# A change to a kernel

A Trainium2 kernel in raw Bass. Each change is traced through the code before it is run; then its result is given, and at the end why.

## The inputs

From the reference program:

~~~python
D_MODEL = 1024
BATCH = 1
SEQ = 256
DEPTH = 1
GRID_W = 64
CTX_LEN = 256
NORM_EPS = 1e-6
N_MOD = 6
NA_HEADS = 16
NA_HEAD_DIM = 64
NA_WIDTH = NA_HEADS * NA_HEAD_DIM
NA_KH = 8
NA_KW = 16
ROPE_BASE = 10000.0
SSD_WIDTH = 2 * D_MODEL
SSD_HEAD_DIM = 64
SSD_HEADS = SSD_WIDTH // SSD_HEAD_DIM
SSD_GROUPS = 4
SSD_STATE = 128
SSD_CONV = 5
SSD_CHUNK = 128
SSD_XBC = SSD_WIDTH + 2 * SSD_GROUPS * SSD_STATE
N_EXPERTS = 16
EXPERT_FF = 2048
EC_CAPACITY_FACTOR = 2
IN_COLS = 3 * NA_WIDTH + SSD_WIDTH + SSD_XBC + 2 * SSD_HEADS + 2 * D_MODEL
DEPTH_2 = 2
HEAD_DIM = 64
A_HEADS = 4
A_VDIM = 2 * HEAD_DIM
B_HEADS = 8
B_BRANCHES = ((128, 1), (512, 4), (2048, 16))
B_BLOCK = 128
C_HEADS = 16
C_Q_RANK = 384
C_KV_RANK = 256
C_NOPE = 64
C_ROPE = 32
C_VDIM = 64
C_SCALE = (C_NOPE + C_ROPE) ** -0.5
IDX_HEADS = 8
IDX_DIM = 64
IDX_ROPE = 32
TOPK_MAX = 256
Q_BLOCK = 128
D_FF = 4 * D_MODEL
PLE_DIM = 256
ROPE_THETA = 10000.0
EPS = 1e-6
N_EVEN = (DEPTH_2 + 1) // 2
F32 = jnp.float32
def setup_inputs(seed=0):
    out = dict(first_inputs(seed))
    for name, value in second_inputs(seed + 1).items():
        if name != "x":
            out[name + "_2"] = value
    return out
def setup_inputs(seed=0):
    import zlib
    import numpy as np
    out = dict(_drawn_inputs(seed))
    spreads = {}
    factors = {'norm_post_ffn': 3.268,
     'na_rpb': 7.136,
     'ssd_d_skip': 4.442,
     'g_cq_2': 2.743,
     'g_ckv_2': 5.435}
    for name, (base, spread) in spreads.items():
        noise = np.random.default_rng([zlib.crc32(name.encode()), seed]).standard_normal(out[name].shape)
        drawn = base * np.exp(spread * noise) if base else spread * noise
        out[name] = jnp.asarray(drawn.astype(out[name].dtype))
    for name, factor in factors.items():
        out[name] = (out[name] * factor).astype(out[name].dtype)
    return out
~~~

## The kernel

This version passes the check below. Parts that the changes do not touch are left out, as marked.

~~~python
from contextlib import ExitStack
import numpy as np
import concourse.bass as bass
from concourse import mybir
F32 = mybir.dt.float32
F32R = mybir.dt.float32r
ALU = mybir.AluOpType
ACT = mybir.ActivationFunctionType
AX = mybir.AxisListType
P = 128
L = 256
TT = L // P
D = 1024
KT = D // P
EPS = 1e-6
NEG = -1e30
# ... lines 17 to 24 left out
NE, FF, CAP = 16, 2048, 32
# ... lines 26 to 33 left out
ADA_FIRST, ADA_SET = 4, 4
# ... lines 35 to 97 left out
def layouts(v):
# ... lines 99 to 127 left out
    bias = np.where(ok[None], a["na_rpb"][0][:, dr, dc], f(NEG)).astype(f)
# ... lines 129 to 163 left out
def build(nc, d, out):
    es = ExitStack()
    with es:
        def sb(name, shape, dt=F32):
            return es.enter_context(nc.sbuf_tensor(name, shape, dt))
        def sem(name):
            return es.enter_context(nc.semaphore(name))
# ... lines 171 to 189 left out
        router = sb("router", [P, KT, NE])
# ... lines 191 to 197 left out
        small = sb("small", [P, 64])
        epsc = sb("epsc", [P, 1])
        bank = [es.enter_context(nc.psum_tensor(f"bank{i}", [P, 512], F32)) for i in range(8)]
# ... lines 201 to 208 left out
        ident, ones = cm("ident"), cm("ones")
# ... lines 210 to 231 left out
        dve_step, act_step, pool_step = sem("dve_step"), sem("act_step"), sem("pool_step")
        grow_in, grow_loaded = sem("grow_in"), sem("grow_loaded")
# ... lines 234 to 238 left out
        post_squared, post_gained, post_std, x_done, norm_std, norm_done, turn_ready, hn_made = (sem(n) for n in (
# ... lines 240 to 247 left out
            def link(ins):
                counts[id(s)] = counts.get(id(s), 0) + 1
                ins.then_inc(s, 1)
                eng.wait_ge(s, counts[id(s)])
# ... lines 252 to 407 left out
        def feat_groups(pe, name, blocks, rows, t0, t1, first, n_groups, ready=None):
# ... lines 409 to 482 left out
        MERGE, EXPERTS, ATTENTION, MLP, PLE, LATENT = range(6)
        POSTED, NORMED = [0, 1, 2, 3, 5, 6], [0, 1, 2, 4, 5]
        x_halves = [[xres[:, t, 512 * h:512 * h + 512] for h in range(2)] for t in range(TT)]
        hn = work[:, 0:KT * L].rearrange("p (k l) -> p k l", k=KT)
        xnm = work[:, KT * L:KT * L + TT * D].rearrange("p (t n) -> p t n", t=TT)
# ... lines 488 to 490 left out
        def root_of_rows(act, halves, junk, c, done, squared=None, first=0):
            link = stepper(act, act_step)
            for h, (ready, n, src) in enumerate(halves):
# ... lines 494 to 500 left out
                if h == 0:
                    link(act.activation(small[:, c + 2:c + 3], small[:, c:c + 1], ACT.Identity, bias=epsc[:, :], scale=1.0 / D))
            act.activation(small[:, c + 3:c + 4], small[:, c + 1:c + 2], ACT.Sqrt, bias=small[:, c + 2:c + 3], scale=1.0 / D).then_inc(done, 1)
        def norm_act(act, end, t):
            root_of_rows(act, [(x_done, 4 * end + 2 * t + h + 1, x_halves[t][h]) for h in range(2)],
                         [xnm[:, t, 512 * h:512 * h + 512] for h in range(2)], 48 + 8 * t, norm_std)
        def norm_dve(dve, end, t):
# ... lines 508 to 510 left out
            dve.wait_ge(norm_std, 2 * NORMED.index(end) + t + 1)
            link(dve.reciprocal(small[:, c:c + 1], small[:, c - 1:c]))
            for h in range(2):
                dve.tensor_scalar(xnm[:, t, 512 * h:512 * h + 512], x_halves[t][h], small[:, c:c + 1], None, ALU.mult).then_inc(norm_done, 1)
# ... lines 515 to 523 left out
                    wait_turned(pe, end, 3 + k // 4)
            return ready
        def wait_turned(pe, end, n):
# ... lines 527 to 533 stand in the diff
                    pe.wait_ge(x_done, 4 * end + 2 * t + j + 1)
                    src = xres[:, t, :]
                for k in range(4):
                    last = pe.transpose(turn_bank(end, t, j)[:, k * P:(k + 1) * P], src[:, (4 * j + k) * P:(4 * j + k + 1) * P], ident)
                last.then_inc(turn_ready, 1)
        def turned_tile(dve, end, t, mul=None, parts=False, lower=None):
            link = stepper(dve, dve_step)
            lower = hn_lo if lower is None else lower
            for j in range(2):
                dve.wait_ge(turn_ready, 4 * end + 2 * t + j + 1)
                dst = hn[:, 4 * j:4 * j + 4, t * P:(t + 1) * P]
                src = turn_bank(end, t, j)[:, :].rearrange("p (k q) -> p k q", k=4)
                if mul is None and parts:
                    hi, lo = (x[:, 4 * j:4 * j + 4, t * P:(t + 1) * P] for x in (hn_hi, gate_lo))
                    link(dve.tensor_copy(hi, src))
                    dve.tensor_tensor(lo, src, hi, ALU.subtract).then_inc(hn_made, 1)
# ... lines 550 to 581 left out
        def gained(dve, end, tmp, t, h):
            dve.wait_ge(post_squared, 4 * POSTED.index(end) + 2 * t + h + 1)
            dve.tensor_tensor(tmp[:, 2 * t + h, :], bank[4 + 2 * t + h][:, :], grow[:, 512 * h:512 * h + 512], ALU.mult).then_inc(post_gained, 1)
        def residual(dve, end, tmp, t):
            link = stepper(dve, dve_step)
            c = 36 + 8 * t
            dve.wait_ge(post_std, 2 * POSTED.index(end) + t + 1)
            link(dve.reciprocal(small[:, c:c + 1], small[:, c - 1:c]))
            dve.wait_ge(post_gained, 4 * POSTED.index(end) + 2 * t + 2)
            for h in range(2):
                x = x_halves[t][h]
                dve.scalar_tensor_tensor(x, tmp[:, 2 * t + h, :], small[:, c:c + 1], x, ALU.mult, ALU.add).then_inc(x_done, 1)
        def close_dve(dve, end, tmp, mul=None, parts=False, together=False, before_last=None):
# ... lines 595 to 629 left out
        whole_made, upper_made = sem("whole_made"), sem("upper_made")
        x_taken, ctx_taken, x_made, ctx_made = sem("x_taken"), sem("ctx_taken"), sem("x_made"), sem("ctx_made")
        mul1_ready, first_halves = sem("mul1_ready"), sem("first_halves")
        def first_root(act, i):
            act.wait_ge(sq_done, 2 * i + 2)
            act.activation(small[:, 8 + 2 * i:10 + 2 * i], small[:, 2 * i:2 * i + 2], ACT.Sqrt, bias=epsc[:, :], scale=1.0 / D).then_inc(std_done, 1)
        def first_norm(dve, i, src, xn):
# ... lines 637 to 639 left out
            for t in range(TT):
                dve.tensor_scalar(xn[:, t, :], src[:, t, :], small[:, 16 + 2 * i + t:17 + 2 * i + t], None, ALU.mult).then_inc(xn_done, 1)
# ... lines 642 to 647 left out
        def upper_rows(act, i, k):
            act.activation(hT_hi[:, k, i * L:(i + 1) * L], (xT, cT)[i][:, k, :], ACT.Identity,
                           bias=(mod, modc)[i][:, k:k + 1], scale=mul1[:, i, k:k + 1]).then_inc(upper_made, 1)
        def whole_rows(dve, i, k):
            dve.tensor_scalar((x_whole, c_whole)[i][:, k, :], (xT, cT)[i][:, k, :], mul1[:, i, k:k + 1],
                              (mod, modc)[i][:, k:k + 1], ALU.mult, ALU.add).then_inc(whole_made, 1)
        def lower_rows(eng, i, k, made):
            eng.wait_ge(whole_made, KT * i + k + 1)
            eng.wait_ge(upper_made, KT * i + k + 1)
            eng.tensor_tensor(hT_lo[:, k, i * L:(i + 1) * L], (x_whole, c_whole)[i][:, k, :], hT_hi[:, k, i * L:(i + 1) * L],
                              ALU.subtract).then_inc(made, 1)
# ... lines 659 to 698 left out
        def ada_set(pe, i, b, row=0):
            wait_chunk(pe, f"ada{i}")
            w = slot(f"ada{i}")
            left = 2 * (ADA_SET - 1 - row)
# ... lines 703 to 782 left out
        router_sum = small[:, 0:NE]
# ... lines 784 to 787 left out
        def grow_pe(pe, i, gdiag):
            pe.wait_ge(gdiag_ready, 2 * i + 2)
            for h in range(2):
                pe.matmul(bank[4 + h][:, :], ones, gdiag[:, 4 * h:4 * h + 4, :], start=True, stop=True).then_inc(grow_ready, 1)
# ... lines 792 to 893 left out
        def att_dve(dve, A, after, lam_of=None, between={}):
            link = stepper(dve, dve_step)
            n = A.units * A.parts
            def bias(i):
# ... lines 898 to 958 left out
        def head_values(A, v, PT, heads, causal, first, store, banks=(4, 5)):
# ... lines 960 to 1017 left out
        def first_queries(pe):
            x = [t[:, :, 0:L] for t in hT]
            def add(w, b, k, i, first=False, last=False):
                return pe.matmul(bank[b][:, 0:L], w[:, k, b % 2 * P:b % 2 * P + P], x[i][:, k, :], start=first, stop=last,
                                 skip_group_check=True)
# ... lines 1023 to 1293 left out
        sp = work[:, dt_at:dt_at + 6 * 256].rearrange("p (i t h) -> p i t h", i=6, t=4)
# ... lines 1295 to 1301 left out
        (dt_rest, dt_table, dt_ready, acs_at_ready, acs_done, dt_made, at_done, ctxw_done,
         sums_out) = (sem(n) for n in (
            "dt_rest", "dt_table", "dt_ready", "acs_at_ready", "acs_done", "dt_made", "at_done",
            "ctxw_done", "sums_out"))
        (pad_zero, conv_done, conv_silu, xt_ready, xt_done, xw_done, h0_ready, h0_done, yoff_ready, yoff_done, cb_ready,
         cb_done, seg_lowered, seg_exp, seg_done, y_ready, y_gated, y_sq, y_tot, y_std, y_norm) = (sem(n) for n in (
# ... lines 1308 to 1310 left out
        abc_in = [sem(f"abc_in{i}") for i in range(2)]
# ... lines 1312 to 1326 left out
        gdiag4 = r4.take(KT, P)
        merged = sem("merged")
        o_gates_y_rounded, o_y_made = sem("o_gates_y_rounded"), sem("o_y_made")
        oT_hi, oT_lo = parts_in_work("oT_hi", [P, KT, L], r4.at), parts_in_work("oT_lo", [P, KT, L], AFTER_H)
        r4.take(KT * L)
# ... lines 1332 to 1338 stand in the diff
            name, i, t1 = ((f"xs{g}", b, 2 * L), (f"b{g}", 0, 2 * L), (f"c{g}", 0, L))[max(0, b - GB + 1)]
            feat_groups(pe, name, i, hT, 0, t1, GROUP[f"xs{g}"] + b, 1)
        dtT = kT_halves[0].rearrange("p b l -> p (b l)")[0:2 * SSD_HEADS, 0:2 * L]
# ... lines 1342 to 1347 left out
        def dt_rows_act(act):
            act.wait_ge(dt_made, 1)
            act.copy(dtT, bank[5][0:2 * SSD_HEADS, 0:2 * L]).then_inc(dt_table, 1)
        def dt_rows_turn(pe):
            pe.wait_ge(dt_table, 1)
            for i in range(4):
                last = pe.transpose(bank[5][:, 64 * i:64 * i + 64], dtT[:, i * P:(i + 1) * P], ident[0:2 * SSD_HEADS, 0:2 * SSD_HEADS])
            last.then_inc(gemm_ready, 1)
        def dt_sums(pe):
            pe.wait_ge(dt_ready, 1)
            F, B = slice(0, 32), slice(32, 64)
            def total(col, terms):
                for i, (m, tile, cols) in enumerate(terms):
                    r = pe.matmul(bank[4][:, col:col + 32], m, av[:, tile, cols], start=i == 0, stop=i == len(terms) - 1)
# ... lines 1362 to 1364 left out
            total(32, [(ge, 0, B), (ones, 1, B)])
# ... lines 1366 to 1370 left out
            total(224, [(lt, 3, B), (ones, 2, B)]).then_inc(acs_at_ready, 1)
# ... lines 1372 to 1376 left out
        def dt_exp_act(act):
            act.activation(nega, heads[:, 0:64], ACT.Exp).then_inc(dt_table, 1)
            act.wait_ge(dt_rest, 1)
            act.activation(sp[:, 2], sp[:, 1], ACT.Exp).then_inc(dt_table, 1)
        def dt_log_act(act):
            act.wait_ge(dt_rest, 2)
            act.activation(sp[:, 4], sp[:, 3], ACT.Ln).then_inc(dt_table, 1)
        def sums_act(act):
# ... lines 1385 to 1387 left out
            act.activation(eacs, b[:, 0:128].rearrange("p (t h) -> p t h", t=TT), ACT.Exp).then_inc(ctxw_done, 1)
            act.activation(wctx, b[:, 128:256].rearrange("p (t h) -> p t h", t=TT), ACT.Exp).then_inc(ctxw_done, 1)
        dt_x, dt_na, dt_e, dt_u, dt_ln, dt_t = (sp[:, i] for i in range(6))
        def dt_exponents_dve(dve):
# ... lines 1392 to 1394 left out
            dve.tensor_tensor(dt_x, ps, heads[:, 64:128].unsqueeze(1).broadcast_to([P, 4, 64]), ALU.add).then_inc(gemm_freed, 1)
            dve.wait_ge(gemm_freed, n + 1)
            dve.scalar_tensor_tensor(dt_na, dt_x, -1.0, dt_x, ALU.mult, ALU.min).then_inc(dt_rest, 1)
        def dt_quotients_dve(dve):
            link = stepper(dve, dve_step)
            dve.wait_ge(dt_table, 3)
            dve.tensor_scalar(dt_u, dt_e, 1.0, None, ALU.add).then_inc(dt_rest, 1)
# ... lines 1402 to 1429 left out
        def ssd_pool(pool):
# ... lines 1431 to 1434 left out
            for name in units:
                if SPLIT[SPLIT.index(name) - 1].startswith("z"):
                    pool.wait_ge(lo_made, SPLIT.index(name))
# ... lines 1438 to 1444 left out
        def pair_product(pe, g, blk):
# ... lines 1446 to 1450 left out
            for t in range(TT):
                pe.matmul(o[:, t * P:(t + 1) * P], yoff[:, t, blk * P:(blk + 1) * P], ident, start=t == 0, stop=False,
                          skip_group_check=True)
# ... lines 1454 to 1705 left out
        def ssd_dve(dve):
# ... lines 1707 to 1728 left out
            def split_z(g, u):
                dve.wait_ge(lo_made, SPLIT.index(f"z{g}_{u}"))
# ... lines 1731 to 1835 left out
            normalise(g)
            dve.wait_ge(o_gates_y_rounded, 1)
            dve.tensor_tensor(oT_lo[:, :, :], oT, oT_hi[:, :, :], ALU.subtract).then_inc(o_y_made, 1)
# ... lines 1839 to 1856 stand in the diff
            feat_groups(pe, "na", 0, (oT_hi, oT_lo), 0, L, GROUP["na"], 8)
            grow_pe(pe, 0, gdiag4)
# ... lines 1859 to 1874 left out
            pe.wait_ge(grow_in, 2)
            rows_product3(pe, "out", (uT_hi, uT_lo), lambda pe: turn_tile(pe, MERGE, 0), merged)
            logits(pe, 0)
        MERGE_UNITS = [n for n in SPLIT if n.startswith(("na_", "ssd_", "out"))][3:]
        def merge_act(act):
# ... lines 1880 to 1882 left out
            for i in range(2):
                h = slice(8 * i, 8 * i + 8)
                act.wait_ge(y_norm, 8 * i + 8)
                act.copy(yT_hi[:, h, :], yT[:, h, :]).then_inc(o_gates_y_rounded, 1)
            act.activation(gT[:, 8:16, :], gT[:, 8:16, :], ACT.Sigmoid).then_inc(o_gates_y_rounded, 1)
            for name in MERGE_UNITS:
# ... lines 1889 to 1903 stand in the diff
            def split_next():
                split_lower(dve, next(merge_splits))
            for i in range(2):
                h = slice(8 * i, 8 * i + 8)
                dve.wait_ge(o_gates_y_rounded, i + 3)
                dve.tensor_tensor(yT_lo[:, h, :], yT[:, h, :], yT_hi[:, h, :], ALU.subtract).then_inc(o_y_made, 1)
# ... lines 1910 to 1918 left out
            for i in range(8):
# ... lines 1920 to 1923 left out
                link(dve.tensor_tensor(uT[:, i, :], uT[:, i, :], ut[:, i % 2, :], ALU.add))
                link(dve.tensor_copy(uT_hi[:, i, :], uT[:, i, :]))
                dve.tensor_tensor(uT_lo[:, i, :], uT[:, i, :], uT_hi[:, i, :], ALU.subtract).then_inc(merged, 1)
# ... lines 1927 to 1933 left out
            for h in range(2):
                gained(dve, MERGE, tmp4, 0, h)
            residual(dve, MERGE, tmp4, 0)
            norm_dve(dve, MERGE, 0)
# ... lines 1938 to 1943 stand in the diff
        pick5 = parts_in_work("pick5", [P, TT, NE, CAP], 0)
        r5 = Region(SPARE_AT[0])
# ... lines 1946 to 1953 left out
        pg = r5.take(2, 2, L)
        assert r5.at >= GDIAG_AT + KT * P
        aff = r5.take(TT, NE)
        affT = r5.take(L)
        left = r5.take(L)
        top = r5.take(4, 8)
        place = r5.take(3, L)
        code = r5.take(TT, NE)
        xn_hi, xn_lo = parts_in_work("xn_hi", [P, TT, D], r5.at), parts_in_work("xn_lo", [P, TT, D], KT * L)
# ... lines 1963 to 1966 left out
        (logits_ready, aff_max, aff_exp, aff_done, aff_code_turned, place_pick_ready, gather_ready, gather_read,
         pgt_ready, pgt_done, pgate_done, pg_zeroed, xn_rounded, xn_split) = (sem(n) for n in (
             "logits_ready", "aff_max", "aff_exp", "aff_done", "aff_code_turned", "place_pick_ready",
             "gather_ready", "gather_read", "pgt_ready", "pgt_done", "pgate_done", "pg_zeroed", "xn_rounded", "xn_split"))
        (expert_used, gate_ready, up_ready, down_ready, xg_staged, pg_staged, gate_acted, hid_done, hid_turned, hid_copied,
         yo_done, scattered) = (sem(n) for n in (
             "expert_used", "gate_ready", "up_ready", "down_ready", "xg_staged", "pg_staged", "gate_acted", "hid_done",
# ... lines 1974 to 2013 stand in the diff
            for k in range(first, last):
                n, b = KT * half + k, bank[2 + k % 2][:, 0:HALF * CAP]
                if n >= 2:
# ... lines 2017 to 2024 stand in the diff
        def gathered(dve, half):
            for k in range(KT):
                dve.wait_ge(gather_ready, KT * half + k + 1)
                dve.tensor_scalar(xgT[:, HALF * (1 - half):HALF * (2 - half), k, :],
                                  bank[2 + k % 2][:, 0:HALF * CAP].rearrange("p (e c) -> p e c", e=HALF),
                                  mul2[:, k:k + 1], mod[:, 24 + k:25 + k], ALU.mult, ALU.add).then_inc(gather_read, 1)
        def turn_gates(pe):
            for g in range(8):
                if g >= 2:
                    pe.wait_ge(pgt_done, g - 1)
                for i in range(4):
                    e, t = 2 * g + i // 2, i % 2
                    pe.wait_ge(pgate_done, 2 * e + t + 1)
                    last = pe.transpose(bank[g % 2][:, i * P:(i + 1) * P], pick_g[:, (2 * e + t) % NE], ident)
                last.then_inc(pgt_ready, 1)
        def route_pool(pool):
            pool.wait_ge(grow_ready, 2)
            grow_pool_in(pool, 1, gdiag4)
            pool.wait_ge(rows_ready, ROWS["out"] + 4)
            pool.memset(pg, 0.0).then_inc(pg_zeroed, 1)
# ... lines 2045 to 2051 stand in the diff
                    pool.wait_ge(pgt_ready, (i - NE) // 4 + 1)
                pool.tensor_tensor(pick_g[:, i % NE], pick5[:, t, e, :].unsqueeze(1).broadcast_to([P, 4, CAP]),
                                   aff[:, t, e:e + 1].unsqueeze(2).broadcast_to([P, 4, CAP]), ALU.mult).then_inc(pgate_done, 1)
        def route_dve(dve):
# ... lines 2056 to 2080 stand in the diff
            for r in range(CAP // 8):
# ... lines 2082 to 2092 stand in the diff
                    dve.tensor_tensor(pick5[:, t, experts], code[:, t, experts].unsqueeze(2).broadcast_to([P, HALF, CAP]),
                                      numbers.unsqueeze(1).broadcast_to([P, HALF, CAP]), ALU.is_equal).then_inc(place_pick_ready, 1)
            picks(0)
# ... lines 2096 to 2098 left out
        more = work[:, MORE_AT:MORE_AT + MORE * SLOT].rearrange("p (s n) -> p s n", s=MORE)
        spare = [work[:, at:at + SLOT] for at in SPARE_AT]
        more_full = [sem(f"more_full{i}") for i in range(MORE)]
# ... lines 2102 to 2109 stand in the diff
            return FIRST_PLACE[:k].count(FIRST_PLACE[k]) if first else k // PLACES
        def expert_place(s):
            return (None, s) if s < MORE else ((FE + s - MORE) % SLOTS, None)
        def expert_full(first, k):
            if first and k in SPARE_CHUNKS:
                return spare_full[SPARE_CHUNKS.index(k)]
# ... lines 2116 to 2125 left out
        def expert_memory(first, k):
            if first and k in SPARE_CHUNKS:
                return spare[SPARE_CHUNKS.index(k)]
# ... lines 2129 to 2132 left out
        def expert_pe(pe, e, e2):
# ... lines 2134 to 2137 left out
            for which, ready in ((0, gate_ready), (1, up_ready)):
# ... lines 2139 to 2142 left out
                for c in range(4):
# ... lines 2144 to 2148 left out
                    for k2 in range(2):
                        for n in range(4):
                            last = pe.matmul(bank[which][32 * n:32 * n + 32, :], rows[:, 2 * c + k2, :],
# ... lines 2152 to 2159 stand in the diff
            pe.wait_ge(hid_done, e + 2)
            for b in range(4):
                last = pe.transpose(bank[2][:, b * P:(b + 1) * P], hid[:, e2, b * P:(b + 1) * P], ident)
# ... lines 2163 to 2165 left out
            for n in range(4):
# ... lines 2167 to 2169 left out
                for b in range(4):
                    for half in range(2):
                        q = 2 * half + b % 2
                        last = pe.matmul(bank[3][32 * q:32 * q + 32, :], hidT[:, e2, b * P + 32 * n:b * P + 32 * n + 32],
                                         w[:, b, 512 * half:512 * half + 512], start=n == 0 and b < 2,
                                         stop=n == 3 and b >= 2, tile_position=(0, 32 * q))
                last.then_inc(expert_used if n < 3 else down_ready, 1)
                if first and n == 1:
                    turn_gates(pe)
# ... lines 2179 to 2189 stand in the diff
            with pe.Fori(1, NE // 2) as i:
                for e2 in range(2):
                    expert_pe(pe, 2 * i + e2, e2)
        def expert_act(act, e, e2):
# ... lines 2194 to 2196 left out
            act.copy(hidT[:, e2, :], bank[2][:, :]).then_inc(hid_copied, 1)
# ... lines 2198 to 2200 left out
            act.copy(yo[:, e2, :], bank[3][:, :]).then_inc(yo_done, 1)
# ... lines 2202 to 2211 left out
        def expert_dve(dve, e, e2, at):
            dve.wait_ge(scattered, 4 * e + 4)
            dve.tensor_scalar(xg[:, e2], xgT[:, bass.ds(e + at, 1)].rearrange("p e k c -> p (e k) c"), 1.0, None, ALU.mult).then_inc(xg_staged, 1)
            for half in range(2):
                p0 = 64 * half
                dve.tensor_scalar(pg[p0:p0 + 64, e2, half, :], PgT[p0:p0 + 64, bass.ds(e, 1), :].rearrange("p e l -> p (e l)"),
# ... lines 2218 to 2221 left out
        def experts_dve(dve):
            dve.sem_inc(hid_done, 1)
            dve.sem_inc(scattered, 8)
# ... lines 2225 to 2235 left out
        def expert_dve_first(dve, e):
            dve.wait_ge(scattered, 4 * e + 4)
# ... lines 2238 to 2240 left out
            else:
                dve.tensor_scalar(xg[:, e], xgT[:, HALF + e], 1.0, None, ALU.mult).then_inc(xg_staged, 1)
            dve.wait_ge(gate_acted, e + 2)
# ... lines 2244 to 2249 stand in the diff
        tab_in, pT_in = sem("tab_in"), sem("pT_in")
        hid_crossed, hid_squared, hid_rounded, hid_made = sem("hid_crossed"), sem("hid_squared"), sem("hid_rounded"), sem("hid_made")
        HID = AFTER_N + KT * L
# ... lines 2253 to 2259 left out
        tmpm = xnm.rearrange("p t (h n) -> p (t h) n", h=2)
# ... lines 2261 to 2283 left out
        def take_ple(act, l, i):
            t, h = i // 2, i % 2
            act.wait_ge(pp_ready, 4 * l + i + 1)
            act.copy(ppl[:, t, 512 * h:512 * h + 512], ple_bank(i)[:, :]).then_inc(pp_taken, 1)
# ... lines 2288 to 2328 left out
        def mlp_act(act, l):
            units = units_of(l)
            split_upper(act, units[SPLIT_EARLY])
            def round_hid(m):
                act.wait_ge(hid_squared, 2 * UPS * l + m + 1)
                act.copy(hid_hi[:, m, :], hid_s[:, m % HID_BUFS, :]).then_inc(hid_rounded, 1)
            for i in range(UPS):
                for m in (2 * i, 2 * i + 1):
# ... lines 2337 to 2340 left out
                    act.copy(hid_s[:, m % HID_BUFS, :], bank[n % 4][:, L:2 * L]).then_inc(hid_crossed, 1)
# ... lines 2342 to 2355 left out
        def mlp_dve(dve, l):
            units = units_of(l)
            dve.wait_ge(lo_made, SPLIT.index(units[SPLIT_EARLY]))
            split_lower(dve, units[SPLIT_EARLY])
            def lower_hid(m):
                dve.wait_ge(hid_rounded, 2 * UPS * l + m + 1)
                dve.tensor_tensor(hid_lo[:, m, :], hid_s[:, m % HID_BUFS, :], hid_hi[:, m, :], ALU.subtract).then_inc(hid_made, 1)
            for i in range(UPS):
                for m in (2 * i, 2 * i + 1):
# ... lines 2365 to 2367 left out
                    dve.tensor_tensor(s, s, bank[n % 4][:, 0:L], ALU.add).then_inc(gemm_freed, 1)
# ... lines 2369 to 2503 left out
        def ab_proj_dve(dve):
# ... lines 2505 to 2520 left out
            for i in range(2):
                dve.tensor_tensor_reduce(out=oA[:, i, 0:HD], in0=hv[:, 2 * i, :], in1=hv[:, 2 * i + 1, :], scale=1.0, scalar=0.0,
                                         op0=ALU.mult, op1=ALU.add, accum_out=lam[:, i:i + 1]).then_inc(lam_sub_sum, 1)
# ... lines 2524 to 2566 left out
        def ab_att_act(act):
# ... lines 2568 to 2572 left out
            act.activation(sub[:, 1, :], sub[:, 0, :], ACT.Sqrt, bias=epsc[:, :], scale=1.0 / P).then_inc(lam_sub_root, 1)
# ... lines 2574 to 2576 left out
        def ab_att_dve(dve):
# ... lines 2578 to 2585 left out
            dve.tensor_reduce(sub[:, 0, :], oA2, AX.X, ALU.add).then_inc(lam_sub_sum, 1)
# ... lines 2587 to 2623 left out
        q_rotated, sel_done = sem("q_rotated"), sem("sel_done")
        (c_std, c_norm, c_rot, ct_ready, ct_out, ix_ready, ix_relu, ix_added) = (sem(n) for n in (
             "c_std", "c_norm", "c_rot", "ct_ready", "ct_out", "ix_ready", "ix_relu", "ix_added"))
        AC = Attention(2 * C_HEADS, 1, lambda u: causal_w(unit(u)[1]), lambda u: bsel[:, unit(u)[1], 0:causal_w(unit(u)[1])], C_SCALE, lambda i: s_c[:, i % SOFT, :], pr_c,
                       lambda u: PT_c[:, head_of(u) % 3, 0:unit(u)[1] + 1, unit(u)[1] * P:unit(u)[1] * P + P], (3, 6), (1, 2, 7, 0))
        AC.together = 1
        AC.values_first = counted["values"]
# ... lines 2631 to 2637 stand in the diff
        def turned_latent_input(dve, t):
            turned_tile(dve, PLE, t, pc("mix_pre2", 8, 8), True, cin_lo)
        def c_pe(pe):
# ... lines 2641 to 2730 left out
        def c_act(act):
# ... lines 2732 to 2739 left out
            def round_latent(i):
                act.wait_ge(ct_ready, i + 1)
                gain = pc("cq", i) if i < 3 else pc("ckv", i - 3)
                act.activation(latT_hi[:, i, :], latent_bank(i)[:, 0:L], ACT.Copy, scale=gain).then_inc(lat_rounded, 1)
            for i, (c, t) in enumerate(((1, 0), (0, 0), (0, 1), (1, 1))):
# ... lines 2745 to 2747 left out
                act.copy(cct[:, t, 512 * c:512 * c + w], bank[n % 4][:, 0:w]).then_inc(gemm_freed, 1)
# ... lines 2749 to 2801 left out
        def c_dve(dve):
            link = stepper(dve, dve_step)
            def turned_block(i):
                b = latent_bank(i)
                dve.wait_ge(ct_ready, i + 1)
                if i < 5:
                    gain = pc("cq", i) if i < 3 else pc("ckv", i - 3)
                    dve.wait_ge(lat_rounded, ROUNDED_ROWS + i + 1)
# ... lines 2810 to 2862 left out
            for qt in range(TT):
                w = causal_w(qt)
                a, m = acc[:, qt, 0:w], mask_of(0, qt)
                for h in range(IDX_HEADS):
                    n = IDX_HEADS * qt + h
                    dve.wait_ge(ix_relu, n + 1)
                    dve.scalar_tensor_tensor(a, relu[:, n % 2, 0:w], wi[:, qt, h:h + 1], m if h == 0 else a, ALU.mult, ALU.add).then_inc(ix_added, 1)
# ... lines 2870 to 2879 left out
            dve.wait_ge(lo_made, SPLIT.index("uq_3"))
# ... lines 2881 to 2885 left out
        out_in = sem("out_in")
        block = es.enter_context(nc.Block())
        @block.sync
        def _(sp):
            sp.dma_start(cc, d["cc"]).then_inc(first_in, 16)
            sp.dma_start(ident, d["cst"][:, 0:P]).then_inc(first_in, 16)
            def load(c):
                src, kt, n, _ = chunks[c]
                if c >= SLOTS and chunks[c - SLOTS] is not None:
                    sp.wait_ge(*chunks[c - SLOTS][3])
                sp.dma_start(ring[:, c % SLOTS, 0:kt * n], src).then_inc(slot_full[c % SLOTS], 16)
            for c in range(FE):
                load(c)
                if c == ADA_FIRST - 1:
                    sp.dma_start(pcol[:, :], d["pcol"]).then_inc(pcol_in, 16)
                elif c == CHUNK["q0_0"]:
                    sp.dma_start(ctx, d["ctx"].rearrange("(t p) n -> p t n", p=P)).then_inc(ctx_in, 16)
                    sp.dma_start(cst[:, P:NCST], d["cst"][:, P:NCST]).then_inc(tables_in, 16)
                elif c == CHUNK["q0_1"]:
                    sp.dma_start(tab_na, d["tab"][:, 0:4, :]).then_inc(tables_in, 16)
                    sp.dma_start(heads[:, :], d["heads"].partition_broadcast(P).rearrange("q o n -> q (o n)")).then_inc(tables_in, 16)
                    sp.dma_start(tokt[:, :, :, :], d["tokt"]).then_inc(tables_in, 16)
                    sp.dma_start(router[:, :, :], d["w_router"].rearrange("(t p) n -> p t n", p=P)).then_inc(tables_in, 16)
# ... lines 2909 to 2912 left out
            def expert_left(k, e):
                which, c = k // 4, k % 4
                if c == 3:
                    return (gate_ready, up_ready, down_ready)[which], e + 1
                return expert_used, e * 9 + (3 * which + c + 1)
            def load_first_expert():
                sources = list(expert_sources(0))
                def bring(k):
                    sp.dma_start(expert_memory(True, k), sources[k]).then_inc(expert_full(True, k)[0], 16)
                sp.wait_ge(gemm_ready, GROUP["ssd"] + 8)
# ... lines 2923 to 2937 stand in the diff
                    if k >= PLACES:
                        sp.wait_ge(*expert_left(k - PLACES, e))
                    else:
                        sp.wait_ge(*expert_left(12 - PLACES + k, e - 1))
                    sp.dma_start(expert_memory(False, k), src).then_inc(expert_full(False, k)[0], 16)
            load_first_expert()
            with sp.Fori(1, NE) as e:
                load_expert(e)
            after = FE + EXPERT_KEPT * NE
            for c in range(after, len(chunks)):
                if c < after + SLOTS:
                    sp.wait_ge(*expert_left(12 - SLOTS + c - after, NE - 1))
                load(c)
            for t, h, done in ((0, slice(0, D), 2), (1, slice(0, 512), 3), (1, slice(512, D), 4)):
                sp.wait_ge(x_done, 4 * 7 + done)
                sp.dma_start(out[0, t * P:(t + 1) * P, h], xres[:, t, h]).then_inc(out_in, 16)
            sp.wait_ge(out_in, 48)
# ... lines 2955 to 3065 left out
~~~

## The check

Each version is built for the chip and then run in the instruction-level simulator with its race detector on. The run must end, and the outputs must be finite and agree with the reference within bounds. A version can fail by a data race, a semaphore race, a deadlock, NaN or inf, wrong values, a read of memory that it has not written, or a refusal by the build. The simulator fills memory that was never written with NaN and refuses most reads of bytes that still belong to an earlier tile.

## Change 1, to the kernel above

~~~diff
--- before.py
+++ after.py
@@ -527,7 +527,7 @@
             pe.wait_ge(hn_made, 4 * (end - 1) + n)
         def turn_tile(pe, end, t):
             for j in range(2):
-                if end in NORMED:
+                if end in NORMED and (end, t) != (MERGE, 1):
                     pe.wait_ge(norm_done, 4 * NORMED.index(end) + 2 * t + j + 1)
                     src = xnm[:, t, :]
                 else:
@@ -1332,7 +1332,7 @@
         uT_hi, uT_lo = oT_hi, parts_in_work("uT_lo", [P, KT, L], UT_AT)
         yT_hi, yT_lo = parts_in_work("yT_hi", [P, 16, L], r4.at), parts_in_work("yT_lo", [P, 16, L], AFTER_O)
         r4.take(16 * L)
-        row_turned, row_turned_act = sem("row_turned"), sem("row_turned_act")
+        row_turned, shift_ready = sem("row_turned"), sem("shift_ready")
         def conv_of(b):
             return conv[:, b] if b < 5 else convC.unsqueeze(1)
         def x_block(pe, g, b):
@@ -1839,18 +1839,19 @@
             dve.wait_ge(lo_made, SPLIT.index("na_0"))
             for u in range(3):
                 split_lower(dve, f"na_{u}")
-        def logits_start(pe, t):
-            pe.matmul(bank[t][:, 0:NE], ones, router_sum, start=True, stop=False)
+        def logits_start(pe):
+            pe.matmul(bank[0][:, 0:NE], ones, router_sum, start=True, stop=False)
+        def logits_shift(pe):
+            pe.matmul(bank[4][:, 0:NE], ones, router_sum, start=True, stop=True).then_inc(shift_ready, 1)
         def logits(pe, t):
             for k in range(KT):
                 if t == 0 and k == 0:
                     pe.wait_ge(row_turned, 2)
-                    logits_start(pe, t)
-                elif k == 0:
-                    pe.wait_ge(row_turned, 3)
-                elif t == 1 and k == 4:
-                    pe.wait_ge(row_turned_act, 1)
-                last = pe.matmul(bank[t][:, 0:NE], hn[:, k, t * P:(t + 1) * P], router[:, k, :], start=False, stop=k == KT - 1)
+                    logits_start(pe)
+                elif t == 1 and k % 4 == 0:
+                    pe.wait_ge(row_turned, 3 + k // 4)
+                last = pe.matmul(bank[t][:, 0:NE], hn[:, k, t * P:(t + 1) * P], router[:, k, :],
+                                 start=t == 1 and k == 0, stop=k == KT - 1)
             last.then_inc(logits_ready, 1)
         def merge_pe(pe):
             pe.wait_ge(o_y_made, 1)
@@ -1889,15 +1890,12 @@
                 split_upper(act, name)
             for t in range(TT):
                 post_act(act, MERGE, rows_ready, [ROWS["out"] + j + 1 for j in range(4)], tmp4, t)
-                if t == 1:
+                norm_act(act, MERGE, t)
+                if t == 0:
                     round_rows(act, 0)
-                norm_act(act, MERGE, t)
         def turned_row(dve, t, j):
             dve.wait_ge(turn_ready, 4 * MERGE + 2 * t + j + 1)
             dve.tensor_copy(hn[:, 4 * j:4 * j + 4, t * P:(t + 1) * P], bank[2 * t + j][:, :].rearrange("p (k q) -> p k q", k=4)).then_inc(row_turned, 1)
-        def turned_row_act(act, t, j):
-            act.wait_ge(turn_ready, 4 * MERGE + 2 * t + j + 1)
-            act.copy(hn[:, 4 * j:4 * j + 4, t * P:(t + 1) * P], bank[2 * t + j][:, :].rearrange("p (k q) -> p k q", k=4)).then_inc(row_turned_act, 1)
         def merge_dve(dve):
             link = stepper(dve, dve_step)
             merge_splits = iter(MERGE_UNITS)
@@ -1938,6 +1936,7 @@
             gained(dve, MERGE, tmp4, 1, 0)
             for j in range(2):
                 turned_row(dve, 0, j)
+            route_lower(dve, 0)
             gained(dve, MERGE, tmp4, 1, 1)
             residual(dve, MERGE, tmp4, 1)
         MORE_AT = AFTER_N
@@ -1974,40 +1973,49 @@
              "hid_turned", "hid_copied", "yo_done", "scattered"))
         def route_exp(act, t):
             act.wait_ge(aff_max, t + 1)
-            act.activation(aff[:, t, :], bank[t][:, 0:NE], ACT.Exp, bias=small[:, 26 + t:27 + t],
+            act.activation(aff[:, t, :], (bank[0][:, 0:NE], aff[:, 1, :])[t], ACT.Exp, bias=small[:, 26 + t:27 + t],
                            accum_out=small[:, 28 + t:29 + t]).then_inc(aff_exp, 1)
         def round_rows(act, t):
             act.wait_ge(norm_done, 4 * NORMED.index(MERGE) + 2 * t + 2)
             act.copy(xn_hi[:, t, :], xnm[:, t, :]).then_inc(xn_rounded, 1)
+        def round_row(act, h):
+            cols = slice(512 * h, 512 * h + 512)
+            act.wait_ge(norm_done, 4 * NORMED.index(MERGE) + 2 + h + 1)
+            act.copy(xn_hi[:, 1, cols], xnm[:, 1, cols]).then_inc(xn_rounded, 1)
+        def route_lower(dve, t):
+            dve.wait_ge(xn_rounded, t + 1)
+            dve.wait_ge(turn_ready, 4 * MERGE + 2 * t + 2)
+            dve.tensor_tensor(xn_lo[:, t, :], xnm[:, t, :], xn_hi[:, t, :], ALU.subtract).then_inc(xn_split, 1)
+        def route_lower_half(dve, h):
+            cols = slice(512 * h, 512 * h + 512)
+            dve.wait_ge(xn_rounded, 2 + h)
+            dve.tensor_tensor(xn_lo[:, 1, cols], xnm[:, 1, cols], xn_hi[:, 1, cols], ALU.subtract).then_inc(xn_split, 1)
         def route_act(act):
             route_exp(act, 0)
-            turned_row_act(act, 1, 1)
-            round_rows(act, 1)
+            round_row(act, 0)
             route_exp(act, 1)
+            round_row(act, 1)
             grow_out(act.copy, act, 1)
         def turned_gates_act(act):
             for g in range(8):
                 act.wait_ge(pgt_ready, g + 1)
                 act.copy(PgT.rearrange("p e l -> p (e l)")[:, 512 * g:512 * g + 512], bank[g % 2][:, :]).then_inc(pgt_done, 1)
         def route_pe(pe):
-            grow_pe(pe, 1, gdiag4)
-            logits_start(pe, 1)
+            logits_shift(pe)
             turn_tile(pe, MERGE, 1)
             logits(pe, 1)
             pe.wait_ge(aff_done, 2)
             for t in range(TT):
                 last = pe.transpose(bank[2][0:NE, t * P:(t + 1) * P], aff[:, t, :], ident)
             last.then_inc(aff_code_turned, 1)
-            pe.wait_ge(pg_zeroed, 1)
-            for j in (2, 3, 0, 1):
-                if j == 0:
-                    pe.wait_ge(grow_in, 4)
-                pe.matmul(bank[4 + j][:, :], pg[:, 0, 0, 0:P], pg[:, 0].rearrange("p h l -> p (h l)"), start=True, stop=False, skip_group_check=True)
-            pe.wait_ge(place_pick_ready, 1)
-            for t in range(TT):
-                last = pe.transpose(bank[3][:, NE * t:NE * t + NE], place[0:NE, 2, t * P:(t + 1) * P], ident[0:NE, 0:NE])
-            last.then_inc(aff_code_turned, 1)
-            gather(pe, 0, 0, 4)
+            grow_pe(pe, 1, gdiag4)
+            for i in range(2):
+                pe.wait_ge(place_pick_ready, i + 1)
+                for t in range(TT):
+                    c = NE * t
+                    last = pe.transpose(bank[(1, 3)[i]][:, c:c + NE], place[0:NE, 2 * i, t * P:(t + 1) * P], ident[0:NE, 0:NE])
+                last.then_inc(aff_code_turned, 1)
+            gather(pe, 0, 0, 2)
         HALF = NE // 2
         def gather(pe, half, first, last):
             experts = slice(HALF * half, HALF * half + HALF)
@@ -2017,8 +2025,8 @@
                     pe.wait_ge(gather_read, n - 1)
                 for t in range(TT):
                     if k == 0:
-                        pe.wait_ge(place_pick_ready, 2 * half + t + 2)
-                        pe.wait_ge(xn_split, t + 1)
+                        pe.wait_ge(place_pick_ready, 2 * half + t + 3)
+                        pe.wait_ge(xn_split, 2 * t + 1)
                     pe.matmul(b, xn_hi[:, t, k * P:(k + 1) * P], pick5[:, t, experts], start=t == 0, stop=False)
                     done = pe.matmul(b, xn_lo[:, t, k * P:(k + 1) * P], pick5[:, t, experts], start=False, stop=t == TT - 1)
                 done.then_inc(gather_ready, 1)
@@ -2045,7 +2053,7 @@
             for i in range(2 * NE):
                 e, t = i // 2, i % 2
                 if i % NE == 0:
-                    pool.wait_ge(place_pick_ready, 3 + 2 * (i // NE))
+                    pool.wait_ge(place_pick_ready, 4 + 2 * (i // NE))
                 if i == 0:
                     pool.wait_ge(expert_used, SPARE_CHUNKS[0] + 1)
                 if i >= NE:
@@ -2056,25 +2064,25 @@
             link = stepper(dve, dve_step)
             def largest(t):
                 dve.wait_ge(logits_ready, t + 1)
-                link(dve.tensor_reduce(small[:, 24 + t:25 + t], bank[t][:, 0:NE], AX.X, ALU.max))
+                if t == 1:
+                    link(dve.scalar_tensor_tensor(aff[:, 1, :], bank[1][:, 0:NE], small[:, 60:61], router_sum, ALU.mult, ALU.add))
+                link(dve.tensor_reduce(small[:, 24 + t:25 + t], (bank[0][:, 0:NE], aff[:, 1, :])[t], AX.X, ALU.max))
                 dve.tensor_scalar(small[:, 26 + t:27 + t], small[:, 24 + t:25 + t], -1.0, None, ALU.mult).then_inc(aff_max, 1)
             def shares(t):
                 dve.wait_ge(aff_exp, t + 1)
                 link(dve.reciprocal(small[:, 30 + t:31 + t], small[:, 28 + t:29 + t]))
                 dve.tensor_scalar(aff[:, t, :], aff[:, t, :], small[:, 30 + t:31 + t], None, ALU.mult).then_inc(aff_done, 1)
-            def lower_rows(t):
-                dve.wait_ge(xn_rounded, t + 1)
-                dve.wait_ge(turn_ready, 4 * MERGE + 2 * t + 2)
-                dve.tensor_tensor(xn_lo[:, t, :], xnm[:, t, :], xn_hi[:, t, :], ALU.subtract).then_inc(xn_split, 1)
+            for j in range(2):
+                turned_row(dve, 1, j)
             largest(0)
-            lower_rows(0)
+            dve.wait_ge(shift_ready, 1)
+            link(dve.tensor_copy(router_sum, bank[4][:, 0:NE]))
             norm_dve(dve, MERGE, 1)
-            turned_row(dve, 1, 0)
+            link(dve.memset(place[0:NE, 1, :], 1.0))
+            largest(1)
             shares(0)
-            link(dve.memset(place[0:NE, 1, :], 1.0))
-            lower_rows(1)
-            largest(1)
             shares(1)
+            route_lower_half(dve, 0)
             dve.wait_ge(aff_code_turned, 1)
             link(dve.tensor_copy(affT[0:NE, :], bank[2][0:NE, 0:L]))
             src = affT
@@ -2082,11 +2090,15 @@
                 link(dve.max(top[0:NE, r, :], src[0:NE, :]))
                 link(dve.match_replace(left[0:NE, :], top[0:NE, r, :], src[0:NE, :], -1.0))
                 src = left
-            link(dve.tensor_scalar(place[0:NE, 0, :], left[0:NE, :], -1.0, None, ALU.is_equal))
-            link(dve.tensor_tensor_scan(place[0:NE, 2, :], place[0:NE, 1, :], place[0:NE, 0, :], 0.0, ALU.mult, ALU.add))
-            dve.tensor_tensor(place[0:NE, 2, :], place[0:NE, 2, :], place[0:NE, 0, :], ALU.mult).then_inc(place_pick_ready, 1)
+            dve.tensor_scalar(place[0:NE, 0, :], left[0:NE, :], -1.0, None, ALU.is_equal).then_inc(place_pick_ready, 1)
+            dve.wait_ge(place_pick_ready, 1)
+            dve.tensor_tensor_scan(place[0:NE, 2, :], place[0:NE, 1, :], place[0:NE, 0, :], 0.0, ALU.mult, ALU.add).then_inc(place_pick_ready, 1)
+            route_lower_half(dve, 1)
+            chosen, placed = (bank[i][:, 0:TT * NE].rearrange("p (t e) -> p t e", t=TT) for i in (1, 3))
             dve.wait_ge(aff_code_turned, 2)
-            link(dve.tensor_copy(code, bank[3][:, 0:2 * NE].rearrange("p (t e) -> p t e", t=TT)))
+            link(dve.tensor_copy(code, chosen))
+            dve.wait_ge(aff_code_turned, 3)
+            link(dve.tensor_tensor(code, code, placed, ALU.mult))
             def picks(half):
                 experts = slice(HALF * half, HALF * half + HALF)
                 for t in range(TT):
@@ -2102,8 +2114,8 @@
         spare_full = [(pcol_in, 32), (ctx_in, 32)]
         PLACES = SLOTS + MORE
         assert 12 % PLACES == 0 and EXPERT_KEPT == 12 // PLACES * SLOTS
-        SPARE_CHUNKS = 1, 5
-        FIRST_PLACE = [2, None, 3, 4, 5, None, 0, 1, 2, 3, 4, 5]
+        SPARE_CHUNKS = 2, 5
+        FIRST_PLACE = [2, 3, None, 4, 5, None, 0, 1, 2, 3, 4, 5]
         def place_of(first, k):
             return FIRST_PLACE[k] if first else k % PLACES
         def round_of(first, k):
@@ -2152,8 +2164,8 @@
                                              w[:, k2, 512 * n:512 * n + 512], start=c == 0 and k2 == 0,
                                              stop=c == 3 and k2 == 1, tile_position=(0, 32 * n))
                     last.then_inc(expert_used if c < 3 else ready, 1)
-                    if first and k < 2:
-                        gather(pe, 0, 4 + 2 * k, 6 + 2 * k)
+                    if first and k < 3:
+                        gather(pe, 0, 2 + 2 * k, 4 + 2 * k)
                     if first and k == 7:
                         gather(pe, 1, 0, KT)
                         pe.wait_ge(gather_read, 2 * KT)
@@ -2179,11 +2191,13 @@
             pe.wait_ge(yo_done, e + 2)
             if first:
                 pe.wait_ge(pgt_done, 8)
+                pe.wait_ge(grow_in, 4)
+                pe.wait_ge(pg_zeroed, 1)
             pe.wait_ge(pg_staged, 2 * e + 2)
             for t in range(TT):
                 for half in range(2):
                     pe.matmul(bank[4 + 2 * t + half][:, :], pg[:, e2, half, t * P:(t + 1) * P], yo[:, e2, :],
-                              start=False, stop=False, skip_group_check=True).then_inc(scattered, 1)
+                              start=first, stop=False, skip_group_check=True).then_inc(scattered, 1)
         def experts_pe(pe):
             for e in range(2):
                 expert_pe(pe, e, e)
@@ -2244,6 +2258,7 @@
             dve.wait_ge(up_ready, e + 1)
             dve.tensor_tensor(hid[:, e, :], bank[1][:, :], sg[:, e, :], ALU.mult).then_inc(hid_done, 1)
             dve.wait_ge(pgt_done, 1)
+            dve.wait_ge(pg_zeroed, 1)
             for half in range(2):
                 p0 = 64 * half
                 dve.tensor_scalar(pg[p0:p0 + 64, e, half, :], PgT[p0:p0 + 64, e, :], 1.0, None, ALU.mult).then_inc(pg_staged, 1)
@@ -2631,7 +2646,7 @@
         AC.hooks = head_values(AC, v_c, PT_c, C_HEADS, True, counted["values"], lambda blk: oTc[:, blk, :])
         N_TURNED = 7
         C_LOWERED = "qi_1", "uk", "uv", "uq_0", "uq_1", "uq_2"
-        lat_rounded, ROUNDED_ROWS = xn_rounded, TT
+        lat_rounded, ROUNDED_ROWS = xn_rounded, TT + 1
         latT = latT_hi, latT_lo
         def latent_bank(i):
             return bank[(6, 7, 4, 5, 6, 7, 6)[i]]
@@ -2923,15 +2938,15 @@
                 bring(6)
                 bring(7)
                 sp.wait_ge(gemm_freed, GROUP["ssd"] + 8)
-                bring(1)
-                for k in (0, 2, 3, 4):
+                bring(2)
+                for k in (0, 1, 3, 4):
                     sp.wait_ge(*chunks[FE - SLOTS + FIRST_PLACE[k] - MORE][3])
                     bring(k)
                 sp.wait_ge(x_done, 4 * MERGE + 4)
                 sp.wait_ge(grow_ready, 4)
                 bring(5)
                 for k in range(8, 12):
-                    sp.wait_ge(*expert_left((0, 2, 3, 4)[k - 8], 0))
+                    sp.wait_ge(*expert_left((0, 1, 3, 4)[k - 8], 0))
                     bring(k)
             def load_expert(e):
                 for k, src in enumerate(expert_sources(e)):
~~~

### Trace

1. Hunks in order.
- `turn_tile`: (MERGE, 1) now transposes `xres` after `x_done`, not `xnm`.
- Semaphore `row_turned_act` becomes `shift_ready`.
- `logits_start` is fixed to bank[0]. New `logits_shift` writes bank[4][:, 0:16]. Tile 1 logits get `start` at k=0 and wait `row_turned` 3, 4.
- `merge_act`: `round_rows(0)` follows `norm_act(0)`; `turned_row_act` is removed.
- `merge_dve`: `route_lower(dve, 0)` is inserted.
- `route_exp(1)` reads `aff[:, 1]`. New `round_row`, `route_lower`, `route_lower_half` touch `xn_rounded` and `xn_split`.
- `route_pe`: `grow_pe(1)` moves later, the zeroing matmuls into banks 4-7 go, transposes write banks 1 and 3, `gather(0, 0, 2)`.
- `gather` and `route_pool`: `place_pick_ready` counts rise by 1; `xn_split` is waited at 2t+1.
- `route_dve`: reordered; reads `small[:, 60:61]`, rewrites `router_sum`, forms `code` as a product.
- `SPARE_CHUNKS` and `FIRST_PLACE`; gather for k<3.
- Scatter: `start=first`, with waits `grow_in` 4 and `pg_zeroed` 1; DVE waits `pg_zeroed`.
- `ROUNDED_ROWS` = 3; SP load order.

2. Semaphore counts.
- `row_turned`: `turned_row(0, j)` gives 1, 2 and `turned_row(1, j)` gives 3, 4. `logits(1)` waits 3 at k=0 and 4 at k=4.
- `xn_rounded`: 1 from `round_rows(0)`, 2 and 3 from `round_row`. `route_lower_half` waits 2+h, and `ROUNDED_ROWS` 3 agrees.
- `xn_split`: 1, 2, 3; gather waits 1 (t=0) and 3 (t=1).
- `place_pick_ready`: is_equal 1, scan 2, `picks(0)` 3 and 4, `picks(1)` 5 and 6. Gather half 0 waits 3, 4, half 1 waits 5, 6, and the pool waits 4 and 6.
- `aff_code_turned`: 1, 2, 3, waited in that order.
Each of these has one incrementing engine, and every count is reached.

3. Is `small[:, 60:61]` the reciprocal norm of tile 1? `norm_act` passes c = 48+8t = 56 and writes the root to c+3 = 59. `norm_dve` writes the reciprocal of column c-1 into c, which puts it in column 60; the line setting that c is left out. `norm_dve(MERGE, 1)` precedes `largest(1)` and its reciprocal is linked. `aff[:, 1]` = raw logits × reciprocal + shift, the same algebra as before. The instruction has one PSUM tensor input.

4. `logits_shift` writes bank[4][:, 0:16] as the first instruction of `route_pe`. The earlier readers of bank 4 are `gained(dve, MERGE, tmp4, 0, 0)` and ACT's `post_act` for tile 0. PE has already passed `turn_tile(MERGE, 0)`, which waits `norm_done`. That follows `residual(0)`, which waited `post_std` and `post_gained` 2. Both readers have completed.

5. DVE overwrites `router_sum` with `tensor_copy(router_sum, bank[4][:, 0:NE])` after `shift_ready` 1. PE's two reads of `router_sum` are `logits_start` and `logits_shift`. The Trainium skill, "TensorE: Matmul & The Clock Gate", states that matmuls end in program order, so both reads are complete. The later `grow_pe(pe, 1)` write to bank 4 comes after `aff_done` 2, and the linked copy precedes that on DVE. `router_sum` is columns 0..15, clear of columns 24..31.

6. Raw turn of tile 1. PE waits `x_done` 3 and 4, from `residual(1)`, and transposes into the tile 1 banks, which `turned_row(1, j)` reads as banks 2 and 3. `turn_bank` is left out. `hn` is work[0:2048] and `xnm` is work[2048:4096], so DVE's writes to the two are disjoint. Only DVE reads banks 2 and 3 now. The `aff` transpose into bank 2 follows `logits(1)`, which waited `row_turned` 4.

7. Deadlock check, DVE against ACT.
- ACT order: post(0), norm(0), `round_rows(0)`, post(1), norm(1), exp(0), `round_row(0)`, exp(1), `round_row(1)`, `grow_out`.
- `round_rows(0)` needs `norm_done` 2 from `norm_dve(0)`. That precedes `gained(1, 0)`, the first DVE instruction that needs post(1).
- `route_lower(0)` needs `xn_rounded` 1 and `turn_ready` 2, both available by then.
- exp(0) needs `aff_max` 1 from `largest(0)`, which sits behind `turned_row(1, j)`. Those need PE's turn, which needs only `x_done`.
- `round_row(0)` needs `norm_done` 3 from `norm_dve(1)`, which needs norm(1), earlier on ACT.
- `largest(1)` needs `logits_ready` 2 only; `shares(0)` and `shares(1)` follow their exps.
No cycle forms.

8. `xn_lo` sits at `KT * L`, over `xnm`. `route_lower(0)` writes `xn_lo[:, 0]` after ACT's copy and PE's transposes of `xnm[:, 0]`. Could a half write for tile 1 clobber unread `xnm`? With 4-byte parts it is exactly in place. With 2-byte parts `xn_lo[:, 1]` occupies words 2560..3071, inside `xnm[:, 0]`, which `route_lower(0)` read earlier. DVE has since waited on linked later instructions. `parts_in_work` is left out. PE no longer reads `xnm[:, 1]`, so dropping the `turn_ready` wait for tile 1 loses nothing. The earlier write of `xn_hi[:, 0]` by ACT lands at an address that is not printed.

9. Later `grow_pe(pe, 1, gdiag4)` against r5. The assert keeps `aff` and later buffers beyond `gdiag4`. `pg` may overlap it, but the pool orders `pg`'s memset only after `rows_ready`; the `pg` and `gdiag4` addresses are left out, and the removed order had the same pool waits. SP's `bring(5)` still waits `grow_ready` 4. PE reaches `grow_pe` without needing chunk 5, so that wait is met.

10. `chosen` goes to bank 1 after `aff_done` 2. Bank 1's only remaining reader was `largest(1)`, linked earlier. `placed` goes to bank 3, read after `aff_code_turned` 3. Gather k=1 writes bank 3 after k=0 waited `place_pick_ready` 3, which follows the linked product. DVE copies bank 1 while PE writes bank 3, so no bank is shared. The up matmuls into bank 1 follow gather(0). `code` = mask × cumulative count, as before.

11. Gather coverage: [0,2), then [2,4), [4,6), [6,8) for k = 0, 1, 2. All eight blocks are covered.

12. Scatter `start=first`. The definition of `first` is left out. The unchanged uses `pe.wait_ge(pgt_done, 8)`, `turn_gates` under `first and n == 1`, and SP loading only expert 0 with `True` tie it to expert 0: a second `turn_gates` would overshoot `pgt_ready`. Expert 0 writes each of banks 4..7 whole, on 128 partitions. The Trainium skill, "PSUM — Partial Sum Buffer", states that such a matmul clears the bits and overwrites, so later experts accumulate. `grow_in` 4 covers ACT's reads of banks 4 and 5. Banks 6 and 7 were read before `x_done` 4.

13. Did the removed PE wait on `pg_zeroed` leave a writer unordered? `expert_dve_first` now waits on it before writing `pg`, and PE waits on it before the scatter.

14. Chunk places. k=0,1,3,4 take places 2,3,4,5, and k=8..11 reuse 2,3,4,5 after `expert_left` of 0,1,3,4. `round_of` gives 0 and then 1. The spare chunk 2 is loaded by `bring(2)`. The pool waits `expert_used` 3, which is chunk 2's increment (3·0+2+1). `expert_left(4, 0)` is 4, and PE reaches it without anything that the pool does after its `expert_used` wait.

15. Weighing. No printed line shows a fault, and all counts agree. The riskiest new access is DVE's overwrite of `router_sum` together with the bank 4 reuse, closed by `dve.wait_ge(shift_ready, 1)` and `pe.wait_ge(aff_done, 2)`. The remaining doubt is the unprinted placement of `pg`, `gdiag4` and `xn_hi`, which could give a race. The forecast is a pass.

Verdict before the run: it passes the check (chance of passing: 62 in 100).

### Result

The version passed the check. It also gave the right result on a Trainium2 chip.

## Why change 1 passed

A near version failed with a data race:

~~~text
PsumBankConflict: PSUM bank conflict (core 0): DVE READ(bank1) and the earlier PE WRITE(bank1) both use PSUM bank 1, partitions 0-31, and nothing orders them: the earlier instruction is PE instruction #3434 and engine DVE is only synchronized with PE instructions through #3426.
Prior Instruction I-4502 :  PE Matmult out=[dt.float32@bank1_set:[[512, 128], [1, 16]]] in=[dt.float32@router_set+112:[[128, 128], [1, 16]], dt.float32@work_set+1920:[[29120, 128], [1, 128]]] start_tensor_calc=False stop_tensor_calc=True tile_size=(128, 128) tile_position=(0, 0)  update:S[logits_ready]++1
[cut]
~~~

From that version to this one:

~~~diff
--- before.py
+++ after.py
@@ -1843,5 +1843,5 @@
             pe.matmul(bank[0][:, 0:NE], ones, router_sum, start=True, stop=False)
         def logits_shift(pe):
-            pe.matmul(bank[1][:, NE:2 * NE], ones, router_sum, start=True, stop=True).then_inc(shift_ready, 1)
+            pe.matmul(bank[4][:, 0:NE], ones, router_sum, start=True, stop=True).then_inc(shift_ready, 1)
         def logits(pe, t):
             for k in range(KT):
@@ -2077,5 +2077,5 @@
             largest(0)
             dve.wait_ge(shift_ready, 1)
-            link(dve.tensor_copy(router_sum, bank[1][:, NE:2 * NE]))
+            link(dve.tensor_copy(router_sum, bank[4][:, 0:NE]))
             norm_dve(dve, MERGE, 1)
             link(dve.memset(place[0:NE, 1, :], 1.0))
~~~

The change adds a DVE read of PSUM, `link(dve.tensor_copy(router_sum, bank[4][:, 0:NE]))`, that can overlap PE's `logits(pe, 1)`. Those matmuls wait only for `row_turned` 3 and 4, which DVE raises before it reaches the copy, and the copy waits only for `shift_ready`. The copy and these matmuls are unordered, so they must use different banks.

The rule comes from the Trainium skill, "PSUM — Partial Sum Buffer": two engines on one bank and quadrant collide even on disjoint columns. The message applies the same rule.

The near version kept the shift in `bank[1][:, NE:2 * NE]`, beside the tile 1 logits in columns 0 to 15. I-4502 is the last matmul of `logits(pe, 1)`: it increments `logits_ready`, `router_set+112` is 7 × 16 and `work_set+1920` is 7 × 256 + 128. The DVE instruction is cut from the message, but the code leaves only the copy: `largest(1)` reads bank 1 only after `logits_ready` 2, which I-4502 raises, and `turned_row(dve, 0, 1)` completes before the `row_turned` waits of these matmuls. The gap from #3426 to #3434 is likely those eight matmuls.

Bank 4 is free in that window. Its tile 0 readers finish before the `norm_done` wait in `turn_tile(pe, MERGE, 0)`. Its next PE write, `grow_pe(pe, 1, gdiag4)`, follows `pe.wait_ge(aff_done, 2)`, which DVE raises after the linked copy. The near version on a chip: not run.

The trace in hindsight. Steps 4 and 5 decided it: they ordered bank 4's earlier readers, the copy and the later `grow_pe` write. They did not note that the copy overlaps `logits(pe, 1)`, which is why bank 1 could not hold the shift.

Step 9 is false in "only after `rows_ready`": `route_pool` also waits `grow_ready` 2 first. That wait does not cover the second `grow_pe`, which raises 3 and 4.

Steps 3 (`c`), 4 (`post_act`), 6 (`turn_bank`), 8 (`parts_in_work`), 9 (addresses) and 12 (`first`) rested on left-out lines. The pass settles, for the checker, the doubts on `pg`, `gdiag4`, `xn_hi` and `first`.

To carry over. When a change parks a small result in spare PSUM columns for another engine to read, list every access to that bank by an engine other than the reader that the reader's wait does not cover and that does not wait for its read. Disjoint columns of one bank and quadrant do not separate two engines.
